# A change to a kernel

A Trainium2 kernel in raw Bass. Each change is traced through the code before it is run; then its result is given, and at the end why.

## The inputs

From the reference program:

~~~python
D_MODEL = 1024
BATCH = 1
SEQ = 256
DEPTH = 1
LRU_WIDTH = D_MODEL // 4
LRU_BLOCKS = 4
LRU_BLOCK_W = LRU_WIDTH // LRU_BLOCKS
LRU_CONV = 4
LRU_C = 8.0
GLA_HEADS = 4
GLA_DV = (D_MODEL // 4) // GLA_HEADS
GLA_DK = GLA_DV // 2
GLA_GATE_RANK = 16
GLA_TAU = 16.0
GLA_CHUNK = 64
MOBA_HEADS = 8
MOBA_DH = (D_MODEL // 2) // MOBA_HEADS
MOBA_BLOCK = 256
MOBA_TOPK = 3
MOBA_Q_CHUNK = 128
REL_BUCKETS = 32
REL_MAX_DIST = 128
D_FF = -(-8 * D_MODEL // (3 * 256)) * 256
GLA_QK_W = GLA_HEADS * GLA_DK
GLA_V_W = GLA_HEADS * GLA_DV
MOBA_W = MOBA_HEADS * MOBA_DH
D_MIX = LRU_WIDTH + GLA_V_W + MOBA_W
IN_SPLITS = (LRU_WIDTH, LRU_WIDTH, GLA_QK_W, GLA_QK_W, GLA_V_W, GLA_GATE_RANK, GLA_V_W, MOBA_W, MOBA_W, MOBA_W)
D_IN = sum(IN_SPLITS)
RMS_EPS = 1e-6
NEG_INF = -1e30
DEPTH_2 = 2
CHUNK = 64
N_A = DEPTH_2 // 2
N_B = DEPTH_2 - N_A
CONV_WIDTH = 3
N_HEADS = 16
HEAD_DIM = D_MODEL // N_HEADS
D_FF_2 = -(-8 * D_MODEL // (3 * 256)) * 256
Q_BLOCK = 128
N_MOD = 6
def setup_inputs(seed=0):
    out = dict(first_inputs(seed))
    for name, value in second_inputs(seed + 1).items():
        if name != "x":
            out[name + "_2"] = value
    return out
def setup_inputs(seed=0):
    import zlib
    import numpy as np
    out = dict(_drawn_inputs(seed))
    spreads = {}
    factors = {'post_mix_norm': 3.05,
     'pre_ffn_norm': 3.246,
     'post_ffn_norm': 4.436,
     'lru_ba': 64.0,
     'lru_bx': 44.181,
     'gla_gate_b': 8.0,
     'gla_norm': 3.808,
     'w_ada_kv_2': 3.003,
     'b_ada_kv_2': 8.0,
     'w_k_2': 4.225,
     'w_f_2': 8.0,
     'b_f_2': 6.888,
     'attn_w_q_2': 4.186}
    for name, (base, spread) in spreads.items():
        noise = np.random.default_rng([zlib.crc32(name.encode()), seed]).standard_normal(out[name].shape)
        drawn = base * np.exp(spread * noise) if base else spread * noise
        out[name] = __import__('jax').numpy.asarray(drawn.astype(out[name].dtype))
    for name, factor in factors.items():
        out[name] = (out[name] * factor).astype(out[name].dtype)
    return out
~~~

## The kernel

This version passes the check below. Parts that the changes do not touch are left out, as marked.

~~~python
import math
import numpy as np
import concourse.bass as bass
from concourse import mybir
from concourse.alu_op_type import AluOpType as ALU
F32 = mybir.dt.float32
F32R = mybir.dt.float32r
BF16 = mybir.dt.bfloat16
ACT = mybir.ActivationFunctionType
AX = mybir.AxisListType
P = 128
S = 256
NT = S // P
D = 1024
KB = D // P
DFF = 2816
COLS = 256
TURNS = DFF // COLS
SLOT = KB * COLS
NRAW, NHL, NADA = 6, 3, 2
AHEAD = 2
RMS_EPS, LN_EPS = 1e-6, 1e-5
DEEPNORM_ALPHA = 4.0 ** 0.25
NEG = -1.0e30
LRU, GLA_V, GLA_QK, RANK, MOBA = 256, 256, 128, 16, 512
OFF = dict(zip(("lru_x", "lru_g", "gq", "gk", "gv", "g_lr", "g_out", "mq", "mk", "mv"),
# ... lines 27 to 29 left out
class Track:
    def __init__(self, nc, engine, name):
        self.engine, self.sem, self.n = engine, nc.alloc_semaphore(name), 0
# ... lines 33 to 36 left out
    def wait(self, *tokens):
        for token in tokens:
            if token is not None:
                self.engine.wait_ge(*token)
def build(nc, t):
    pe, act, dve, pool, sp = nc.tensor, nc.scalar, nc.vector, nc.gpsimd, nc.sync
    PE, AC, DV, PO = (Track(nc, e, n) for e, n in ((pe, "pe_done"), (act, "act_done"), (dve, "dve_done"), (pool, "pool_done")))
    def sb(name, shape, dt=F32):
        return nc.alloc_sbuf_tensor(name, list(shape), dt)
    raw = sb("raw", [P, NRAW, SLOT])
    hi = sb("hi", [P, NHL, SLOT], F32R)
    lo = sb("lo", [P, NHL, SLOT], F32R)
    ada_raw = sb("ada_raw", [P, NADA, SLOT])
    x_res = sb("x_res", [P, NT, D])
    xs_a = sb("xs_a", [P, KB, 2, S], F32R)
    xs_b = sb("xs_b", [P, KB, 2, S], F32R)
    half = sb("half", [P, 2, 2, S])
    WORK = 11264
# ... lines 55 to 61 stand in the diff
    folded = sb("folded", [P, 2, 2, KB])
    ada_cols = sb("ada_cols", [P, 14 * KB])
    c_act = sb("c_act", [P, KB])
    small = sb("small", [P, 160])
    ps = nc.alloc_psum_tensor("ps", [P, 8, 512], F32)
    def view(base, at, *shape):
        n = int(np.prod(shape))
        ap = base[:, at:at + n]
        if len(shape) == 2:
            ap = ap.rearrange("p (a b) -> p a b", a=shape[0])
        if len(shape) == 3:
            ap = ap.rearrange("p (a b c) -> p a b c", a=shape[0], b=shape[1])
        return ap
# ... lines 75 to 81 left out
    free = [[] for _ in range(NRAW)]
    next_place = 0
    loaded, split_next, ada_loaded, ada_next, ada_muls = 0, 0, 0, 0, 0
    def load(source, place=None):
        nonlocal loaded, next_place
        if place is None:
            place, next_place = next_place, (next_place + 1) % NRAW
        for token in free[place]:
            sp.wait_ge(*token)
        s = loaded
        loads[place] += 1
        dst = raw[:, place, :].rearrange("p (k n) -> p k n", k=source.shape[1])
        if source.shape[1] * source.shape[2] < SLOT:
            dst = raw[:, place, :].rearrange("p (k n) -> p k n", k=KB)[:, :, 0:source.shape[2]]
        sp.dma_start(dst, source).then_inc(raw_landed[place], 16)
# ... lines 97 to 104 stand in the diff
            split_next += 1
        h = s % NHL
        act.wait_ge(raw_landed[place], landed)
# ... lines 108 to 113 stand in the diff
        return w.rearrange("(k p) n -> p k n", p=P)[:, :, col:col + n]
    def t_source(w, row):
        return w[row:row + 2 * P, :].rearrange("(k p) n -> p k n", p=P)
    def f_matmuls(h, bank, xs, blocks=2, xs_in=None):
        for b in range(blocks):
            out = ps[:, bank + b, :]
            for k in range(KB):
                w = slice(k * COLS + b * P, k * COLS + b * P + P)
                if xs_in is not None and b == 0 and k % 2 == 0:
# ... lines 123 to 125 left out
                last = pe.matmul(out, hi[:, h, w], xs[:, k, :, :].rearrange("p a n -> p (a n)"),
# ... lines 127 to 129 left out
        return last
    first_block = [None]
    def t_matmuls(h, base, xs, k0, first, final):
        for tb in range(NT):
            tok = slice(tb * P, tb * P + P)
            for k in range(2):
                for half_, (xpart, wpart) in [(a, b) for b in ((0, hi), (0, lo), (1, hi)) for a in range(2)]:
                    w = wpart[:, h, k * D + half_ * 512:k * D + half_ * 512 + 512]
                    start = first and k == 0 and xpart == 0 and wpart is hi
                    stop = final and k == 1 and xpart == 1
                    last = pe.matmul(ps[:, base + 2 * tb + half_, :], xs[:, k0 + k, xpart, tok], w,
                                     start=start, stop=stop, skip_group_check=True)
            if final and tb == 0:
                first_block[0] = PE(last)
        return last
    def v_matmuls(h, bank, xs):
        for tb in range(NT):
            out, tok = ps[:, bank, tb * S:tb * S + S], slice(tb * P, tb * P + P)
            for k in range(KB):
                w = slice(k * COLS, k * COLS + COLS)
                for n, (xpart, wpart) in enumerate(((0, hi), (0, lo), (1, hi))):
                    last = pe.matmul(out, xs[:, k, xpart, tok], wpart[:, h, w],
# ... lines 152 to 163 stand in the diff
    acc = view(work, 0, 7, D)
    def ada_source(w, col, part):
        return w[part * 2 * P:(part + 1) * 2 * P, :].rearrange("(k p) n -> p k n", p=P)[:, :, col:col + D]
    ada_queue = []
    def ada_fill():
        nonlocal ada_loaded
        while ada_queue and ada_loaded < ada_next + NADA:
# ... lines 171 to 173 left out
            pool.dma_start(ada_raw[:, q % NADA, :].rearrange("p (k n) -> p k n", k=2), ada_queue.pop(0)).then_inc(ada_landed[q % NADA], 16)
            ada_loaded += 1
    def ada_multiply(dst, part, q_place, landed, muls):
        dve.wait_ge(ada_landed[q_place], landed)
        for k in range(2):
            w = ada_raw[:, q_place, k * D:(k + 1) * D]
            scalar = c_act[:, 2 * part + k:2 * part + k + 1]
            if part == 0 and k == 0:
                last = dve.tensor_scalar(dst, w, scalar, None, ALU.mult)
            else:
                dve.wait_ge(s_ada_mul, muls + k)
                last = dve.scalar_tensor_tensor(dst, w, scalar, dst, ALU.mult, ALU.add)
            last.then_inc(s_ada_mul, 1)
# ... lines 187 to 195 left out
    def ada_finish(pairs, bank, *after):
        PE.wait((s_ada_mul, ada_muls), *after)
        for n, (chunk, index) in enumerate(pairs):
            for b in range(KB):
                last = pe.matmul(ps[:, bank, n * KB + b:n * KB + b + 1], acc[:, index, b * P:(b + 1) * P], ones[:, 0:1],
                                 start=True, stop=True)
        return pairs, bank, PE(last)
    def ada_columns(summed):
# ... lines 204 to 206 left out
        for n, (chunk, index) in enumerate(pairs):
            kv = row_at["b_ada_kv_2"]
            if chunk < 6:
                bias, at = cols_b[:, 0:48], chunk * KB
            elif chunk < 8:
                bias, at = cols_a[:, kv:kv + 16], (chunk - 6) * KB
            else:
                bias, at = cols_b[:, 48:96], (chunk - 8) * KB
# ... lines 215 to 220 left out
    def diagonal(chunk, scratch, *after):
        PO.wait(*after)
        out = scratch.rearrange("p (a n) -> p a n", a=KB)
        column = ada_cols[:, chunk * KB:(chunk + 1) * KB]
        return PO(pool.tensor_tensor(out, ident[:, None, :].to_broadcast([P, KB, P]),
                                     column[:, :, None].to_broadcast([P, KB, P]), ALU.mult))
    def spread(diagonals, dst, scratch, bank, *after):
        PE.wait(diagonals, *after)
        for b in range(KB):
            last = pe.matmul(ps[:, bank + b // 4, (b % 4) * P:(b % 4) * P + P], ones[:, :], scratch[:, b * P:(b + 1) * P],
                             start=True, stop=True)
        AC.wait(PE(last))
# ... lines 233 to 235 left out
    def small_load(engine, group, dst, src):
        engine.dma_start(dst, src).then_inc(small_landed[group], 16)
# ... lines 238 to 276 left out
    def serial(instruction):
        token = PO(instruction)
        PO.wait(token)
        return token
# ... lines 281 to 290 left out
    row_gain = [view(work, 8 * D + n * D, D) for n in range(3)]
# ... lines 292 to 299 left out
    def rstd(mean_square, dst, eps, scale, *after):
        PO.wait(*after)
        a = PO(pool.tensor_scalar(dst, mean_square, scale, eps, ALU.mult, ALU.add))
        PO.wait(a)
        return PO(pool.tensor_tensor(dst, dst, pow_half[:, 0:dst.shape[1]], ALU.pow))
    def split_into(dst, k, source, ready):
        AC.wait(ready)
        h_ok = AC(act.activation(dst[:, k:k + 2, 0, :], source, ACT.Copy))
        DV.wait(h_ok, ready)
        return DV(dve.tensor_tensor(dst[:, k:k + 2, 1, :], source, dst[:, k:k + 2, 0, :].bitcast(F32), ALU.subtract))
    def turn(source, ready, base, bank_free):
        got = []
        for tb in range(NT):
            PE.wait(ready[tb], *(bank_free if tb == 0 else ()))
            for k in range(KB):
                at = (k % 2) * S + tb * P
# ... lines 316 to 319 left out
    def take(turned, dst, scale, shift=None, *after):
        base, got = turned
        AC.wait(*after)
        DV.wait(*after)
# ... lines 324 to 329 left out
        for j in range(KB // 2):
# ... lines 331 to 344 left out
            hi_ok = AC(act.activation(dst[:, 2 * j:2 * j + 2, 0, :], half[:, h, :, :], ACT.Copy))
            if pending is not None:
                out.append(lower(*pending))
            pending = (j, h, hi_ok, tmp_ok)
        out.append(lower(*pending))
        return out
    def f_sum(bank, done, dst, *dst_free):
        h = next_half()
        AC.wait(done, half_free[h])
        low = AC(act.activation(half[:, h, :, :], ps[:, bank:bank + 2, S:2 * S], ACT.Copy))
        DV.wait(low, *dst_free)
        token = DV(dve.tensor_tensor(dst, ps[:, bank:bank + 2, 0:S], half[:, h, :, :], ALU.add))
        half_free[h] = token
        return token
    def f_sum16(bank, done, dst, *dst_free):
        h = next_half()
        AC.wait(done, half_free[h])
        low = AC(act.activation(half[0:16, h, 0, :], ps[0:16, bank, S:2 * S], ACT.Copy))
        DV.wait(low, *dst_free)
        token = DV(dve.tensor_tensor(dst, ps[0:16, bank, 0:S], half[0:16, h, 0, :], ALU.add))
        half_free[h] = token
        return token
    def closed(done):
        return first_block[0], done
    def tokens_out(base):
        return [ps[:, base + 2 * tb:base + 2 * tb + 2, :].rearrange("p a n -> p (a n)") for tb in range(NT)]
    def add_rms(done, Y, gain, gain_ok, scratch_free=None):
        out, r_ok = [], []
        for tb in range(NT):
            ss, r = stats[:, tb:tb + 1], stats[:, 2 + tb:3 + tb]
            AC.wait(done[tb], scratch_free)
            sq = AC(act.activation(scr[tb], Y[tb], ACT.Square, accum_out=ss))
            r_ok.append(rstd(ss, r, RMS_EPS, 1.0 / D, sq))
        for tb in range(NT):
            DV.wait(r_ok[tb], gain_ok)
# ... lines 380 to 385 stand in the diff
        for tb in range(NT):
            ss, r = stats[:, 4 + tb:5 + tb], stats[:, 6 + tb:7 + tb]
            if on_vector:
                DV.wait(ready[tb])
                sq = DV(dve.scalar_tensor_tensor(scr[tb], x_res[:, tb, :], 1.0, x_res[:, tb, :], ALU.mult, ALU.mult, accum_out=ss))
            else:
                AC.wait(ready[tb])
                sq = AC(act.activation(scr[tb], x_res[:, tb, :], ACT.Square, accum_out=ss))
            r_ok.append(rstd(ss, r, RMS_EPS, 1.0 / D, sq))
        for tb in range(NT):
            DV.wait(r_ok[tb])
            out.append(DV(dve.tensor_scalar(scr[tb], x_res[:, tb, :], stats[:, 6 + tb:7 + tb], None, ALU.mult)))
        return out
    def layer_norm(done, Y, gate, gate_ok, *scratch_free):
        norm = []
        DV.wait(gate_ok, *scratch_free)
        for tb in range(NT):
            DV.wait(done[tb])
            a = DV(dve.tensor_tensor(scr[tb], Y[tb], gate, ALU.mult))
            DV.wait(a)
            total, minus_mean, square, r, shift = (bn_tile[:, tb, n:n + 1] for n in range(5))
            z = DV(dve.scalar_tensor_tensor(scr[tb], x_res[:, tb, :], DEEPNORM_ALPHA, scr[tb], ALU.mult, ALU.add, accum_out=total))
            PO.wait(z)
            AC.wait(PO(pool.tensor_scalar(minus_mean, total, -1.0 / D, None, ALU.mult)))
            sq = AC(act.activation(squares, scr[tb], ACT.Square, bias=minus_mean, accum_out=square))
# ... lines 411 to 416 stand in the diff
            if tb == 0:
                AC.wait(norm[tb])
                out.append(AC(act.activation(scr[tb], scr[tb], ACT.Identity, bias=shift, scale=r)))
            else:
                DV.wait(norm[tb])
                out.append(DV(dve.tensor_scalar(scr[tb], scr[tb], r, shift, ALU.mult, ALU.add)))
        return out, a
    def residual(ready, gain, bias, rows_ok, turned):
        for tb in range(NT):
            PO.wait(ready[tb], rows_ok, turned[1][-1])
            serial(pool.tensor_tensor(scr[tb], scr[tb], gain, ALU.mult))
            token = serial(pool.tensor_tensor(x_res[:, tb, :], scr[tb], bias, ALU.add))
# ... lines 429 to 431 left out
    def fold(n, ln, layer, scale_chunk, after):
# ... lines 433 to 435 left out
        DV.wait(after)
        DV(dve.tensor_tensor(folded[:, n, 0, :], g, sc, ALU.mult))
        c = DV(dve.tensor_tensor(folded[:, n, 1, :], b, sc, ALU.mult))
        DV.wait(c)
        c = DV(dve.tensor_tensor(folded[:, n, 1, :], folded[:, n, 1, :], sh, ALU.add))
        return (lambda k: folded[:, n, 0, k:k + 1]), (lambda k: folded[:, n, 1, k:k + 1]), c
    def row_load(n, source, *after):
        PO.wait(*after)
        flat = bass.AP(tensor=source.tensor, offset=source.offset, ap=[[0, P], [1, D]])
# ... lines 445 to 462 stand in the diff
        neg, total = tile[:, 0:8], tile[:, 8:16]
        for tb, (at, n) in enumerate(QUERY_BLOCKS):
            m = DV(dve.tensor_reduce(neg[:, tb * 4:tb * 4 + 4], probs[:, :, at:at + n], AX.X, ALU.max))
        DV.wait(m)
        m = DV(dve.tensor_scalar(neg, neg, -1.0, None, ALU.mult))
        AC.wait(m)
        for j in range(4):
            for tb, (at, n) in enumerate(QUERY_BLOCKS):
                e = AC(act.activation(probs[:, j, at:at + n], probs[:, j, at:at + n], ACT.Exp,
                                      bias=neg[:, tb * 4 + j:tb * 4 + j + 1], accum_out=total[:, tb * 4 + j:tb * 4 + j + 1]))
        return e, total
# ... lines 474 to 488 stand in the diff
        for j in range(4):
            PE.wait(ready[j])
            for c in range(3):
                tr = pe.transpose(ps[:, 4 + j, c * P:(c + 1) * P], probs[:, j, c * P:(c + 1) * P], ident[:, :])
            AC.wait(PE(tr), *free_)
            last = AC(act.activation(probs_t[:, j, :], ps[:, 4 + j, 0:384], ACT.Copy))
        return last
    def weigh(probs_t, values, dst, k, ready, *after):
        PE.wait(ready, *after)
        for j in range(4):
            out = ps[64 * (j % 2):64 * (j % 2) + 64, 4, (j // 2) * S:(j // 2) * S + S]
            pe.matmul(out, values(0, j), probs_t[:, j, 0:S], start=True, stop=False, skip_group_check=True)
            last = pe.matmul(out[:, P:S], values(1, j), probs_t[:, j, S:S + P], start=False, stop=True, skip_group_check=True)
        return split_into(dst, k, ps[:, 4, :].rearrange("p (a n) -> p a n", a=2), PE(last))
    def values(tile, j0):
        return lambda kb, j: tile[:, kb, 64 * (j0 + j):64 * (j0 + j) + 64]
    def head(tile, j0):
        return lambda j: tile[64 * (j % 2):64 * (j % 2) + 64, (j0 + j) // 2, :]
    bank_free = {0: None, 2: None, 4: None, 6: None}
    which = [0]
    def next_bank(bank):
        if bank is None:
# ... lines 511 to 515 left out
    def project(dst, xs, *dst_free, bank=None, xs_in=None):
        b = next_bank(bank)
        PE.wait(bank_free[b])
        bank_free[b] = f_sum(b, gemm(f_matmuls, b, xs, 2, xs_in), dst, *dst_free)
        return bank_free[b]
    def project16(dst, xs, *dst_free, bank=None, xs_in=None):
        b = next_bank(bank)
        PE.wait(bank_free[b])
        bank_free[b] = f_sum16(b, gemm(f_matmuls, b, xs, 1, xs_in), dst, *dst_free)
        return bank_free[b]
    def project_v(dst, xs, *dst_free):
        b = next_bank(None)
        PE.wait(bank_free[b])
        AC.wait(gemm(v_matmuls, b, xs), *dst_free)
        bank_free[b] = AC(act.activation(dst, ps[:, b, :].rearrange("p (a n) -> p a n", a=NT), ACT.Copy))
# ... lines 531 to 541 left out
    probs, probs_t = view(work, 6144, 4, 384), view(work, 7680, 4, 384)
    gqk, gout, gv, lru_g = (view(work, 9216 + 512 * n, 2, S) for n in range(4))
# ... lines 544 to 546 left out
    ri = view(lent, 1032, 4, S)
    aa, uu, hh, tt = (view(lent, 2056 + 512 * n, 2, S) for n in range(4))
# ... lines 549 to 556 left out
    soft, soft2 = sb("soft", [P, 16]), sb("soft2", [P, 16])
# ... lines 558 to 583 left out
    PO.wait(table_ok)
# ... lines 585 to 587 left out
    serial(pool.affine_select(out=gla_mask, in_=gla_mask, compare_op=ALU.is_ge, fill=0.0, base=0, pattern=[[1, P]],
                              channel_multiplier=-1))
# ... lines 590 to 595 left out
    PO.wait(written)
# ... lines 597 to 604 left out
    bank_free[2] = colsb_ok
    bank_free[4] = bank_free[6] = xs_ready[-1]
    which[0] = 2
# ... lines 608 to 612 left out
    def conv(dst, src, taps, weight, bias, ready, *free_):
        DV.wait(ready, *free_)
# ... lines 615 to 626 left out
    PE.wait(flip_ok, bias_in, bank_free[4])
    for n in range(4):
        last = pe.matmul(ps[:, 4 + n, :], flip, from_last[:, 2 * n:2 * n + 2, :].rearrange("p a n -> p (a n)"), start=True, stop=True)
    AC.wait(PE(last))
    bias_ok = AC(act.activation(moba_bias.rearrange("p a n -> p (a n)"), ps[:, 4:8, :].rearrange("p a n -> p (a n)"), ACT.Copy))
    q_ok = project(mq[:, 0:2, :], xs_a)
# ... lines 633 to 636 left out
    k_ok = project(mk[:, 0:2, :], xs_a)
# ... lines 638 to 644 left out
    s_ok = scores(head(mq, 0), head(mk, 0), None, q_ok, k_ok, c1)
    e_ok = softmax(probs, soft, moba_logits(0), s_ok, bias_ok)
    PO.wait(bias_ok)
    pz = serial(pool.memset(xpad[:, :, 0:3], 0.0))
    lx_ok = project(xpad[:, :, 3:], xs_a, pz)
    p_ok = divide(probs, e_ok)
    AC.wait(c1)
    c2 = AC(act.activation(ee, zz, ACT.Abs)); AC.wait(c2)
    c2 = AC(act.activation(ee, ee, ACT.Exp, scale=-1.0)); AC.wait(c2)
    c2 = AC(act.activation(ee, ee, ACT.Ln, bias=1.0))
    gv_ok = project_v(gv, xs_a)
    pt_ok = turn_probs(probs, probs_t, p_ok)
# ... lines 657 to 660 left out
    q_ok = project(mq[:, 2:4, :], xs_a)
    DV.wait(c2)
    c3 = DV(dve.tensor_scalar(zz, zz, 0.0, 1.0 / 16, ALU.min, ALU.mult)); DV.wait(c3)
    c3 = DV(dve.scalar_tensor_tensor(zz, ee, -1.0 / 16, zz, ALU.mult, ALU.add)); DV.wait(c3, ones_ok)
# ... lines 665 to 668 left out
    k_ok = project(mk[:, 2:4, :], xs_a)
    s_ok = scores(head(mq, 4), head(mk, 4), None, q_ok, k_ok, o_ok)
    e_ok = softmax(probs, soft, moba_logits(1), s_ok, pt_ok)
    v_ok = project_v(mv[:, :, COLS:], xs_a)
    b = next_bank(None)
    PE.wait(xc_ok, wab_in, bank_free[b])
    for n in range(4):
        last = pe.matmul(ps[:, b + n // 2, (n % 2) * S:(n % 2) * S + S], wab[:, n, :], xc[:, n % 2, :], start=True, stop=True)
    gates = PE(last)
    p_ok = divide(probs, e_ok)
# ... lines 679 to 682 left out
    bank_free[b] = ri_ok
# ... lines 684 to 689 left out
    a2 = DV(dve.tensor_scalar(sv(1), sv(0), 2.0, None, ALU.add)); DV.wait(a2)
    a2 = DV(dve.reciprocal(sv(1), sv(1))); PO.wait(a2)
# ... lines 692 to 702 left out
    lg_ok = project(lru_g, xs_a)
    pt_ok = turn_probs(probs, probs_t, p_ok)
    go_ok = project(gout, xs_a)
    o_ok2 = weigh(probs_t, values(mv, 4), xs_b, 6, pt_ok, v_ok)
# ... lines 707 to 715 left out
    AC.wait(p_ok[1], p_ok[3])
    e5 = AC(act.activation(decay, last_cum, ACT.Exp))
    DV.wait(e1, e2, qk_ok, masks_ok, pt_ok)
# ... lines 719 to 724 left out
    PE.wait(kd_ok, qd_ok, o_ok2)
    for h in range(4):
        for pr in range(2):
            n = 2 * h + pr
            last = pe.matmul(ps[:, 4 + n // 4, (n % 4) * P:(n % 4) * P + P], kd[:, h, pr * P:(pr + 1) * P], qd[:, pr * P:(pr + 1) * P],
# ... lines 730 to 732 left out
    for tb in range(NT):
        last = pe.transpose(ps[:, 6, tb * P:(tb + 1) * P], klast[:, tb * P:(tb + 1) * P], ident[:, :])
    kt = PE(last)
    AC.wait(kt, kl_ok)
    klt_ok = AC(act.activation(klast_t, ps[:, 6, 0:S].rearrange("p (a n) -> p a n", a=NT), ACT.Copy))
    DV.wait(at_ok)
    for n in range(2):
        am_ok = DV(dve.tensor_tensor(attn[:, 4 * n:4 * n + 4, :], ps[:, 4 + n, :].rearrange("p (a n) -> p a n", a=4),
                                     gla_mask[:, None, :].to_broadcast([P, 4, P]), ALU.mult))
    PE.wait(klt_ok, gv_ok)
    kv_bank = ((6, 0), (7, 0), (6, S))
    for c in range(3):
        rows = slice(64 * (c % 2), 64 * (c % 2) + 64)
        bank, at = kv_bank[c]
        last = pe.matmul(ps[:, bank, at:at + S], klast_t[rows, c // 2, :], gv[rows, c // 2, :], start=True, stop=True)
    kv_ok = PE(last)
    kvs = [ps[:, bank, at:at + S] for bank, at in kv_bank]
    PE.wait(o_ok, bank_free[0], bank_free[2])
# ... lines 751 to 754 left out
    for c in (1, 2):
        f0 = DV(dve.scalar_tensor_tensor(state[:, c, :], state[:, c - 1, :], decay[:, c:c + 1], kvs[c], ALU.mult, ALU.add)); DV.wait(f0)
# ... lines 757 to 760 left out
    for b in range(2):
        w_ok = AC(act.activation(tt[:, b, :], ri[:, b, :], ACT.Tanh, scale=sv(3)[:, b:b + 1]))
    PO.wait(w_ok)
    b1 = PO(pool.tensor_scalar(aa, tt, -1.0, 1.0, ALU.mult, ALU.add))
    DV.wait(w_ok, kt)
    b2 = DV(dve.tensor_scalar(hh, tt, 1.0, None, ALU.add)); DV.wait(b2, b1)
    b3 = DV(dve.tensor_scalar(tt, tt, 1e-30, None, ALU.max))
    b4 = DV(dve.reciprocal(hh, hh)); DV.wait(b4)
    a_ok = DV(dve.tensor_tensor(aa, aa, hh, ALU.mult))
    AC.wait(b3)
    rt = AC(act.activation(tt, tt, ACT.Sqrt))
    PO.wait(ri_ok)
    b7 = serial(pool.tensor_tensor(xc, xc, ri[:, 2:4, :], ALU.mult))
    DV.wait(rt, a_ok)
    b5 = DV(dve.scalar_tensor_tensor(uu, tt, 2.0, hh, ALU.mult, ALU.mult)); DV.wait(b5)
    b6 = DV(dve.memset(uu[:, :, 0:1], 1.0)); DV.wait(b6, b7)
    b8 = DV(dve.tensor_tensor(uu, uu, xc, ALU.mult)); DV.wait(b8)
    PE.wait(st_ok, am_ok)
    first = True
    for hp in range(2):
        for c in range(1, 4):
            pe.matmul(ps[:, 4, hp * S + c * CHUNK:hp * S + (c + 1) * CHUNK], state[:, c - 1, hp * P:(hp + 1) * P],
                      qd[:, c * CHUNK:(c + 1) * CHUNK], start=first, stop=False, skip_group_check=True)
            first = False
    for h in range(4):
        for pr in range(2):
            last = pe.matmul(ps[64 * (h % 2):64 * (h % 2) + 64, 4, (h // 2) * S + pr * P:(h // 2) * S + (pr + 1) * P],
                             gv[:, pr, 64 * h:64 * h + 64], attn[:, 2 * h + pr, :], start=False, stop=True, skip_group_check=True)
    og = PE(last)
# ... lines 790 to 812 stand in the diff
    g4 = DV(dve.tensor_scalar(osq, ps[:, 5, :].rearrange("p (a n) -> p a n", a=2), 1.0 / 64, RMS_EPS, ALU.mult, ALU.add))
    AC.wait(g4)
    g5 = AC(act.activation(osq, osq, ACT.Sqrt))
    PO.wait(g9)
    g10 = serial(pool.tensor_tensor(gsig, gsig, gout, ALU.mult))
    DV.wait(g5)
    g6 = DV(dve.reciprocal(osq, osq))
    DV.wait(g1, g10)
    for b in range(2):
        g8 = DV(dve.scalar_tensor_tensor(oo[:, b, :], oo[:, b, :], col("gla_norm", b), gsig[:, b, :], ALU.mult, ALU.mult))
    DV.wait(g6, g8)
    g11 = DV(dve.tensor_tensor(oo, oo, osq, ALU.mult))
    gla_ok = split_into(xs_b, 2, oo, g11)
    PE.wait(lru_ok)
    gemm(t_matmuls, 0, xs_b, 0, False, False)
    for place in (3, 4, 5):
        free[place] = [lru_ok, og]
    next_place = 3
    names = ("gate_low", "gate_sum", "gate_sig", "silu_ok", "up_low", "up_sum", "h_ok", "h_hi", "h_lo")
    F = {n: nc.alloc_semaphore("ffn_" + n) for n in names}
    hs = xs_b[:, :, :, :].rearrange("p (u k) a n -> p u k a n", u=4)[:, 0:2]
    gg = view(work, 6 * D, 2, 2, S)
    sig = view(work, 7 * D, 2, S)
# ... lines 836 to 840 left out
    def feed_forward(number, weights, x_ok, y_free, scr_free, ada=None, ada_col=0):
        nonlocal loaded, next_place, split_next, gemm_next, ada_loaded, ada_next, ada_muls
        w_gate, w_up, w_down, s0, p0 = weights
        base = number * TURNS
        assert s0 == gemm_next
        wg = w_gate.rearrange("(k p) n -> p k n", p=P)
        wu = w_up.rearrange("(k p) n -> p k n", p=P)
        def gate_part(turn_, s):
            for d, before in enumerate(("gate_sum", "up_sum")):
# ... lines 850 to 852 left out
                f_matmuls((s[0] + d) % NHL, 2 * d, xs_a, 2, x_ok if turn_ is 0 and d == 0 else None).then_inc(s_used, 1)
        def hidden(turn_, s, u):
            n = turn_ + (base + 1)
            for d, name in enumerate(("gate", "up")):
                act.wait_ge(s_used, s[1] + d + 1)
                if turn_ is not 0:
                    act.wait_ge(F[name + "_sum"], base + turn_)
                act.activation(half[:, d, :, :], ps[:, 2 * d:2 * d + 2, S:2 * S], ACT.Copy).then_inc(F[name + "_low"], 1)
                dve.wait_ge(F[name + "_low"], n)
                if turn_ is not 0:
                    dve.wait_ge(F["h_lo"], base + turn_)
                dve.tensor_tensor(gg[:, d, :, :], ps[:, 2 * d:2 * d + 2, 0:S], half[:, d, :, :], ALU.add).then_inc(F[name + "_sum"], 1)
                if d == 0:
                    yield
                    act.wait_ge(F["gate_sum"], n)
                    act.activation(sig, gg[:, 0, :, :], ACT.Sigmoid).then_inc(F["gate_sig"], 1)
# ... lines 869 to 873 left out
            dve.tensor_tensor(gg[:, 1, :, :], gg[:, 0, :, :], gg[:, 1, :, :], ALU.mult).then_inc(F["h_ok"], 1)
            yield
            act.wait_ge(F["h_ok"], n)
            act.activation(hs[:, u, :, 0, :], gg[:, 1, :, :], ACT.Copy).then_inc(F["h_hi"], 1)
            dve.wait_ge(F["h_hi"], n)
            dve.tensor_tensor(hs[:, u, :, 1, :], gg[:, 1, :, :], hs[:, u, :, 0, :].bitcast(F32), ALU.subtract).then_inc(F["h_lo"], 1)
            yield
        def down_part(turn_, s, u):
            pe.wait_ge(s_lo, s[1] + 1)
            pe.wait_ge(F["h_lo"], turn_ + (base + 1))
            t_matmuls(s[0] % NHL, 4, hs[:, u], 0, False, False).then_inc(s_used, 1)
        s = (s0, s0)
        while split_next < s0 + AHEAD:
            split()
# ... lines 888 to 894 stand in the diff
        place_of = lambda n: (n - s0 + p0) % NRAW
        count = {place_of(loop_s + n): 16 * (loads[place_of(loop_s + n)] + 1) for n in range(6)}
        split(loop_s, place_of(loop_s), count[place_of(loop_s)], loop_s)
        parts = hidden(0, s, 0)
        for _ in range(4):
            next(parts)
        iterations = (TURNS - 1) // 2
        for token in [token for place in free for token in place if token[0] is not s_lo]:
            sp.wait_ge(*token)
        with nc.Fori(0, iterations, 1) as i:
            s_reg = i * 6 + loop_s
            for n in range(6):
                turn_col = (i * 2 + (1 + n // 3)) * COLS
                place = place_of(loop_s + n)
# ... lines 909 to 913 left out
                sp.dma_start(raw[:, place, :].rearrange("p (k n) -> p k n", k=src.shape[1]), src).then_inc(raw_landed[place], 16)
            for v in range(2):
# ... lines 916 to 918 left out
                parts = hidden(turn_, s, u)
                def split_at(n):
                    n += 3 * v
                    place = place_of(loop_s + n)
                    split(loop_s + n, place, i * 16 + count[place] + 16 * (n // 6), s_reg + n)
                def ada_at(part):
                    if ada is not None:
                        q = ada_next + part
                        src = ada[part * 2 * P:(part + 1) * 2 * P, bass.ds(i * D + ada_col, D)].rearrange("(k p) n -> p k n", p=P)
# ... lines 928 to 939 left out
                next(parts)
                if ada is not None:
                    next(ada_parts[0])
                split_at(3)
                next(parts)
                next(parts)
                if ada is not None:
                    next(ada_parts[1])
                next(parts)
# ... lines 949 to 952 left out
        split_next = loaded + 1
        gemm_next += 2 + 6 * iterations
        if ada is not None:
            ada_loaded += 4 * iterations
            ada_next += 4 * iterations
            ada_muls += 8 * iterations
        for place in range(NRAW):
            free[place] = [(s_lo, loaded)]
        next_place = place_of(loaded)
# ... lines 962 to 974 stand in the diff
    turned = turn(scr, ready, 4, [g4])
    xs_ready = take(turned, xs_a, lambda k: col("pre_ffn_norm", k))
    rows_ok = row_load(0, t["post_ffn_norm"][0], y_read)
    feed_forward(0, ffn, xs_ready, None, None, t["w_ada_2"][0], D)
    conv_in = t["conv_w_in_2"][0]
    for j in range(4):
        for third in (1, 2, 0):
            load(f_source(conv_in, third * D + j * COLS))
    for n in range(4):
        load(t_source(t["conv_w_out_2"][0], n * 2 * P))
    ada_queue += [ada_source(w, c, part) for w, c in ((t["w_ada_kv_2"], 0), (t["w_ada_kv_2"], D)) for part in range(4)]
    done = last_down(0)
    sums = ada_finish([(c, c) for c in range(3)], 0, (F["up_sum"], TURNS))
    Y = tokens_out(4)
    ready = add_rms(done, Y, row_gain[0], rows_ok)
    mods = ada_columns(sums)
    half_free[0] = half_free[1] = (F["up_sum"], TURNS)
    turned = turn([x_res[:, tb, :] for tb in range(NT)], ready, 0, [mods])
    xs_ready = take(turned, xs_a, acol(1), acol(0), mods)
    which[0] = 0
    bank_free.update({0: xs_ready[0], 2: xs_ready[-1], 4: ready[-1], 6: ready[-1]})
    cpad, cc_, vv_, bb_ = view(work, 6 * D, 2, S + 2), view(work, 6 * D + 520, 2, S), view(work, 6 * D + 1032, 2, S), view(work, 6 * D + 1544, 2, S)
    PO.wait(ready[-1], mods)
    pz = serial(pool.memset(cpad[:, :, 0:2], 0.0))
    ada_fill()
    diag_ok = diagonal(2, row_gain[2])
    mixed, step, mixed_j = None, 0, []
    for j in range(4):
        c_ok = project(cc_, xs_a, mixed, mods, bank=0 if j == 0 else None, xs_in=xs_ready if j == 0 else None)
        ada_step(step // 4, step % 4)
        if j == 2:
            gate_ok = spread(diag_ok, row_gain[1], row_gain[2], 4, ready[-1])
        v_ok = project(vv_, xs_a, mixed)
        PO.wait(c_ok, v_ok, mixed)
        u_ok = serial(pool.tensor_tensor(cpad[:, :, 2:], cc_, vv_, ALU.mult))
        b_ok = project(bb_, xs_a, mixed)
        cv = conv(cc_, cpad, 3, lambda n, b: col("conv_w_2", 8 * n + 2 * j + b), None, u_ok)
        PO.wait(b_ok, cv)
        m_ok = PO(pool.tensor_tensor(bb_, bb_, cc_, ALU.mult))
        ada_step((step + 1) // 4, (step + 1) % 4)
        mixed = split_into(xs_b, 2 * j, bb_, m_ok)
        step += 2
        mixed_j.append(mixed)
    rows_ok = [row_load(0, t["ln1_g_2"][0], mixed), row_load(2, t["ln1_b_2"][0], gate_ok)]
    ffn = ffn_load(t["ffn_w_gate_2"][0], t["ffn_w_up_2"][0], t["ffn_w_down_2"][0])
# ... lines 1020 to 1026 stand in the diff
    scale, shift, f_ok = fold(0, "ln1", 0, 4, mods)
    turned = turn(scr, ready, 0, [mods, bank_free[0], bank_free[2]])
    sums = ada_finish([(6, 0), (7, 1)], 4, y_read)
    xs_ready = take(turned, xs_a, scale, shift, f_ok)
    mods = ada_columns(sums)
    PO.wait(*rows_ok)
    res_ok = residual(ready, row_gain[0], row_gain[2], None, turned)
    rows_ok = row_load(0, t["ln2_g_2"][0], res_ok)
    diag_ok = diagonal(5, row_gain[2], mods)
    feed_forward(1, ffn, xs_ready, mods, res_ok, t["w_ada_2"][1])
# ... lines 1037 to 1041 left out
    for n, src in enumerate(fox):
        load(src, (n + 1) % 3)
    gate_ok = spread(diag_ok, row_gain[1], row_gain[2], 0, (F["gate_sum"], 2 * TURNS))
    rows_ok = [rows_ok, row_load(2, t["ln2_b_2"][0], gate_ok)]
    done = last_down(1)
    PE.wait(gate_ok)
    sums = ada_finish([(8, 1), (9, 2), (10, 3)], 0)
    ready, y_read = layer_norm(done, Y, row_gain[1], gate_ok)
    mods = ada_columns(sums)
    scale, shift, f_ok = fold(0, "ln2", 0, 7, mods)
    scale2, shift2, f_ok = fold(1, "ln2", 0, 9, mods)
    half_free[0] = half_free[1] = (F["up_sum"], 2 * TURNS)
    turned = turn(scr, ready, 4, [y_read])
    xs_ready = take(turned, xs_b, scale, shift, f_ok)
    PO.wait(*rows_ok)
    res_ok = residual(ready, row_gain[0], row_gain[2], None, turned)
    kT = view(lent, 0, KB, S)
# ... lines 1059 to 1065 stand in the diff
    causal = scr[1][:, 0:384]
    serial(pool.memset(causal, 0.0))
    serial(pool.affine_select(out=causal[:, 0:P], in_=causal[:, 0:P], compare_op=ALU.is_ge, fill=NEG, base=0, pattern=[[-1, P]],
                              channel_multiplier=1))
    causal_ok = serial(pool.affine_select(out=causal[:, P:], in_=causal[:, P:], compare_op=ALU.is_ge, fill=NEG, base=P,
                                          pattern=[[-1, S]], channel_multiplier=1))
    ada_fill()
    PE.wait(mods)
    for n in range(4):
        PE.wait(xs_ready[n])
        v_done = gemm(t_matmuls, 0, xs_b, 2 * n, n == 0, n == 3)
# ... lines 1077 to 1082 left out
    v_ok2 = AC(act.activation(vN[:, 1, :], V[1], ACT.Copy))
    bank_free.update({0: v_ok, 2: v_ok2, 4: q_ready[-1], 6: q_ready[-1]})
    zf_ok = project16(zf, xs_b, mods, bank=4)
    k_ok0 = project(kT[:, 0:2, :], xs_b, lent_free, bank=6)
    DV.wait(zf_ok)
    c1 = DV(dve.tensor_scalar(zf, zf, b_f, None, ALU.add))
    AC.wait(c1)
    c2 = AC(act.activation(ef, zf, ACT.Abs)); AC.wait(c2)
    c2 = AC(act.activation(ef, ef, ACT.Exp, scale=-1.0)); AC.wait(c2)
    c2 = AC(act.activation(ef, ef, ACT.Ln, bias=1.0))
# ... lines 1093 to 1110 stand in the diff
        return DV(dve.tensor_scalar(qT[g], qT[g], DH ** -0.5, None, ALU.mult))
# ... lines 1112 to 1118 stand in the diff
    PE.wait(c5, bank_free[4])
    for tb in range(NT):
# ... lines 1121 to 1162 stand in the diff
    ffn = ffn_load(t["ffn_w_gate_2"][1], t["ffn_w_up_2"][1], t["ffn_w_down_2"][1])
    sums = ada_finish([(13, 6)], 5, pt_ok)
    DV.wait(sums[2])
    PE.wait(o_ok3)
    done = closed(fox_output(3))
    ready, y_read = layer_norm(done, tokens_out(0), row_gain[1], gate_ok, res_ok)
    scale, shift, f_ok = fold(0, "ln1", 1, 12, late_mods)
    mods = ada_columns(sums)
    turned = turn(scr, ready, 4, [mods])
    xs_ready = take(turned, xs_a, scale, shift, f_ok)
    PO.wait(*rows_ok)
    res_ok = residual(ready, row_gain[0], row_gain[2], None, turned)
    PE.wait(y_read)
    rows_ok = row_load(0, t["ln2_g_2"][1], res_ok)
    diag_ok = diagonal(13, row_gain[2], mods)
    feed_forward(2, ffn, xs_ready, xs_ready[-1], res_ok)
    gate_ok = spread(diag_ok, row_gain[1], row_gain[2], 0, (F["gate_sum"], 3 * TURNS))
    rows_ok = [rows_ok, row_load(2, t["ln2_b_2"][1], gate_ok)]
    PE.wait(gate_ok)
    done = last_down(2)
    ready, y_read = layer_norm(done, tokens_out(4), row_gain[1], gate_ok, res_ok)
# ... lines 1184 to 1186 left out
    for tb in range(NT):
        DV.wait(ready[tb])
        token = DV(dve.tensor_tensor(scr[tb], scr[tb], row_gain[0], ALU.mult))
        DV.wait(token)
        token = DV(dve.tensor_tensor(scr[tb], scr[tb], row_gain[2], ALU.add))
# ... lines 1192 to 1199 left out
def bucket_onehot():
    n = 255 - np.arange(S)
    nf = np.maximum(n, 1).astype(np.float32)
# ... lines 1203 to 1223 left out
~~~

## The check

Each version is built for the chip and then run in the instruction-level simulator with its race detector on. The run must end, and the outputs must be finite and agree with the reference within bounds. A version can fail by a data race, a semaphore race, a deadlock, NaN or inf, wrong values, a read of memory that it has not written, or a refusal by the build. The simulator fills memory that was never written with NaN and refuses most reads of bytes that still belong to an earlier tile. The race detector takes semaphore waits and drains, with what follows from them, as order. Queue order serves between TensorE's matmuls and transposes, except in the row-tile case below; on another engine it does not order a compute instruction's write after an earlier compute instruction's read, whatever the distance. It also counts as data races, when nothing orders them, two engines on one PSUM bank and 32-partition quadrant, reads included; two matmuls from different row tiles of one tiling mode into one bank and quadrant; and two Pool instructions in which different Q7 cores both read or both write the same 16 partitions, the cores being counted from each operand's start partition. A wait on an engine's compute instruction covers its earlier compute instructions. Most reads of SBUF or PSUM bytes last written under another tensor's name are refused, padding included.

## Change 1, to the kernel above

~~~diff
--- before.py
+++ after.py
@@ -55,7 +55,7 @@
     work = sb("work", [P, WORK])
     ident = sb("ident", [P, P])
     ones = sb("ones", [P, P])
-    zeros16 = sb("zeros16", [P, 512], BF16)
+    zeros16 = sb("zeros16", [P, P], BF16)
     cols_a = sb("cols_a", [P, 88])
     cols_b = sb("cols_b", [P, 96])
     cols_c = sb("cols_c", [P, 64])
@@ -97,8 +97,10 @@
         where[s] = (place, 16 * loads[place])
         free[place] = [(s_lo, s + 1)]
         loaded += 1
-    def split(s=None, place=None, landed=None, s_value=None):
+    held = []
+    def split(s=None, place=None, landed=None, s_value=None, hold=False):
         nonlocal split_next
+        assert not held
         if s is None:
             s = s_value = split_next
             place, landed = where[s]
@@ -108,6 +110,13 @@
         if s >= NHL:
             act.wait_ge(s_used, s_value - NHL + 1)
         act.activation(hi[:, h, :], raw[:, place, :], ACT.Copy).then_inc(s_hi, 1)
+        held.append((h, place, s_value))
+        if not hold:
+            lower_held()
+    def lower_held():
+        if not held:
+            return
+        h, place, s_value = held.pop()
         dve.wait_ge(s_hi, s_value + 1)
         dve.tensor_tensor(lo[:, h, :], raw[:, place, :], hi[:, h, :].bitcast(F32), ALU.subtract).then_inc(s_lo, 1)
     def f_source(w, col, n=COLS):
@@ -152,12 +161,12 @@
                                      start=(k == 0 and n == 0), stop=(k == KB - 1 and n == 2))
         return last
     gemm_next = 0
-    def gemm(kind, *args):
+    def gemm(kind, *args, hold=False):
         nonlocal gemm_next
         s = gemm_next
         gemm_next += 1
         while split_next <= min(s + AHEAD, loaded - 1):
-            split()
+            split(hold=hold and split_next == s + AHEAD)
         pe.wait_ge(s_lo, s + 1)
         kind(s % NHL, *args).then_inc(s_used, 1)
         return (s_used, s + 1)
@@ -380,6 +389,7 @@
             a = DV(dve.scalar_tensor_tensor(scr[tb], Y[tb], stats[:, 2 + tb:3 + tb], gain, ALU.mult, ALU.mult))
             DV.wait(a)
             out.append(DV(dve.tensor_tensor(x_res[:, tb, :], x_res[:, tb, :], scr[tb], ALU.add)))
+        lower_held()
         return out
     def normed(ready, on_vector=False):
         out, r_ok = [], []
@@ -411,6 +421,7 @@
             norm.append(rstd(square, r, LN_EPS, 1.0 / D, sq))
             PO.wait(norm[-1])
             norm[-1] = PO(pool.tensor_tensor(shift, minus_mean, r, ALU.mult))
+        lower_held()
         out = []
         for tb in range(NT):
             total, minus_mean, square, r, shift = (bn_tile[:, tb, n:n + 1] for n in range(5))
@@ -445,18 +456,27 @@
         with nc.allow_non_contiguous_dma(reason="one row on all partitions"):
             return small_load(pool, 9 + n, row_gain[n], flat)
     QUERY_BLOCKS = ((0, P), (P, S))
-    def scores(q, k, minus_f=None, *after):
+    HEAD_ORDER = (1, 2, 3, 0)
+    def scores(q, k, minus_f=None, *after, bank_4=None):
         PE.wait(*after)
-        for j in range(4):
-            for tb, (at, n) in enumerate(QUERY_BLOCKS):
-                out = ps[:, 4 + j, at:at + n]
-                last = pe.matmul(out, q(j)[:, tb * P:tb * P + P], k(j)[:, 0:n], start=True, stop=(minus_f is None))
-                if minus_f is not None:
-                    last = pe.matmul(out, minus_f[0](j), minus_f[1][:, 0:n], start=False, stop=True)
-        return PE(last)
+        done = {}
+        for j in HEAD_ORDER:
+            if j == 0:
+                PE.wait(bank_4)
+            if minus_f is not None:
+                pick, parts = minus_f
+                for n in range(2):
+                    pe.matmul(ps[:, 4 + j, 0:P + S], pick(j), parts[n], start=(n == 0), stop=False, skip_group_check=True)
+            for at, n in QUERY_BLOCKS:
+                tb = at // P
+                last = pe.matmul(ps[:, 4 + j, at:at + n], q(j)[:, tb * P:tb * P + P], k(j)[:, 0:n], start=(minus_f is None), stop=True,
+                                 skip_group_check=True)
+            done[j] = PE(last)
+        return done
     def softmax(probs, tile, logits, done, *free_):
-        DV.wait(done, *free_)
-        for j in range(4):
+        DV.wait(*free_)
+        for j in HEAD_ORDER:
+            DV.wait(done[j])
             for tb, (at, n) in enumerate(QUERY_BLOCKS):
                 read = DV(logits(j, tb, probs[:, j, at:at + n], ps[:, 4 + j, at:at + n]))
         DV.wait(read)
@@ -474,15 +494,11 @@
     def divide(probs, summed):
         e, total = summed
         DV.wait(e)
-        r = DV(dve.reciprocal(total, total))
-        PO.wait(r)
-        DV.wait(r)
+        DV.wait(DV(dve.reciprocal(total, total)))
         out = []
         for j in range(4):
-            engine, track = (dve, DV) if j < 2 else (pool, PO)
             for tb, (at, n) in enumerate(QUERY_BLOCKS):
-                ok = track(engine.tensor_scalar(probs[:, j, at:at + n], probs[:, j, at:at + n],
-                                                total[:, tb * 4 + j:tb * 4 + j + 1], None, ALU.mult))
+                ok = DV(dve.tensor_scalar(probs[:, j, at:at + n], probs[:, j, at:at + n], total[:, tb * 4 + j:tb * 4 + j + 1], None, ALU.mult))
             out.append(ok)
         return out
     def turn_probs(probs, probs_t, ready, *free_):
@@ -790,23 +806,24 @@
     out_gla = ps[:, 4, :].rearrange("p (a n) -> p a n", a=2)
     for b in range(2):
         h_ok = DV(dve.tensor_tensor_scan(hh[:, b, :], aa[:, b, :], uu[:, b, :], 0.0, ALU.mult, ALU.add))
-    PO.wait(lg_ok, w_ok, rt, b5)
-    serial(pool.tensor_tensor(tt, lru_g, lru_g, ALU.mult))
-    serial(pool.tensor_scalar(tt, tt, 0.044715, 1.0, ALU.mult, ALU.add))
-    k1 = serial(pool.tensor_tensor(tt, tt, lru_g, ALU.mult))
-    AC.wait(k1, go_ok, klt_ok, am_ok)
-    k2 = AC(act.activation(tt, tt, ACT.Sigmoid, scale=2.0 * math.sqrt(2.0 / math.pi)))
-    gsig = view(work, 7936 + 512, 2, S)
-    g9 = AC(act.activation(gsig, gout, ACT.Sigmoid))
-    AC.wait(og)
+    gg_ = ri[:, 0:2, :]
+    PO.wait(lg_ok, w_ok)
+    serial(pool.tensor_tensor(gg_, lru_g, lru_g, ALU.mult))
+    serial(pool.tensor_scalar(gg_, gg_, 0.044715, 1.0, ALU.mult, ALU.add))
+    k1 = serial(pool.tensor_tensor(gg_, gg_, lru_g, ALU.mult))
+    AC.wait(og, am_ok)
     g2 = AC(act.activation(osq, out_gla, ACT.Square))
     g1 = AC(act.activation(oo, out_gla, ACT.Copy))
     PE.wait(g2, masks_ok)
     g3 = PE(pe.matmul(ps[:, 5, :], head_ones, osq.rearrange("p a n -> p (a n)"), start=True, stop=True))
+    AC.wait(k1, go_ok, klt_ok)
+    k2 = AC(act.activation(gg_, gg_, ACT.Sigmoid, scale=2.0 * math.sqrt(2.0 / math.pi)))
+    gsig = view(work, 7936 + 512, 2, S)
+    g9 = AC(act.activation(gsig, gout, ACT.Sigmoid))
     PO.wait(k2)
-    k3 = serial(pool.tensor_tensor(tt, tt, lru_g, ALU.mult))
+    k3 = serial(pool.tensor_tensor(gg_, gg_, lru_g, ALU.mult))
     DV.wait(k3, h_ok)
-    k4 = DV(dve.tensor_tensor(hh, hh, tt, ALU.mult))
+    k4 = DV(dve.tensor_tensor(hh, hh, gg_, ALU.mult))
     lru_ok = split_into(xs_b, 0, hh, k4)
     gemm(t_matmuls, 0, xs_b, 6, False, False)
     DV.wait(g3)
@@ -888,7 +905,7 @@
         gate_part(0, s)
         PE.wait(y_free)
         for n in range(4):
-            pe.matmul(ps[:, 4 + n, :], zeros16[:, 0:P], zeros16[:, :], start=True, stop=False, skip_group_check=True)
+            pe.matmul(ps[:, 4 + n, :], zeros16[:, :], zeros16[:, 0:1].to_broadcast([P, 512]), start=True, stop=False, skip_group_check=True)
         AC.wait(x_ok[-1])
         DV.wait(x_ok[-1], scr_free)
         loop_s = s0 + 2
@@ -962,13 +979,13 @@
         load(t_source(w_down, DFF - COLS))
     def last_down(number):
         pe.wait_ge(F["h_lo"], (number + 1) * TURNS)
-        return closed(gemm(t_matmuls, 4, hs[:, (TURNS - 1) % 2], 0, False, True))
+        return closed(gemm(t_matmuls, 4, hs[:, (TURNS - 1) % 2], 0, False, True, hold=True))
     rows_ok = row_load(0, t["post_mix_norm"][0], table_ok, gla_ok)
     ffn = ffn_load(t["w_ffn_gate"][0], t["w_ffn_up"][0], t["w_ffn_down"][0])
     ada_step(0, 2)
     ada_step(0, 3)
     PE.wait(gla_ok)
-    done = closed(gemm(t_matmuls, 0, xs_b, 2, False, True))
+    done = closed(gemm(t_matmuls, 0, xs_b, 2, False, True, hold=True))
     ready = add_rms(done, Y, row_gain[0], rows_ok, gla_ok)
     y_read = ready[-1]
     ready = normed(ready)
@@ -1020,7 +1037,7 @@
     PE.wait(gate_ok, ready[-1])
     for n in range(4):
         PE.wait(mixed_j[n])
-        done = closed(gemm(t_matmuls, 4, xs_b, 2 * n, n == 0, n == 3))
+        done = closed(gemm(t_matmuls, 4, xs_b, 2 * n, n == 0, n == 3, hold=(n == 3)))
     sums = ada_finish([(c, c) for c in range(3, 6)], 0, bank_free[0])
     ready, y_read = layer_norm(done, Y, row_gain[1], gate_ok, mixed)
     mods = ada_columns(sums)
@@ -1059,7 +1076,11 @@
     qT = [view(lent, 2048 + 512 * n, 2, S) for n in range(4)]
     vN = view(lent, 4096, NT, D)
     probs, probs_t = view(work, 0, 4, 384), view(work, 1536, 4, 384)
-    zf, ef, ff, nf = (view(work, 3 * D + S * n, S)[0:16, :] for n in range(4))
+    zf, ef, one, ff = (view(work, 3 * D + S * n, S)[0:16, :] for n in range(4))
+    minus_f_tile = sb("minus_f", [16, 2, 384], F32R)
+    minus_f = [minus_f_tile[:, n, :] for n in range(2)]
+    pick = sb("pick", [16, 16], F32R)
+    pick_ok = AC(act.activation(pick[:, :], ident[0:16, 0:16], ACT.Copy))
     f_cols = small[:, 32:64]
     lent_free = (s_lo, fox_base)
     ada_queue += [ada_source(t["w_ada_2"][1], 5 * D, part) for part in range(4)]
@@ -1093,18 +1114,27 @@
     DV.wait(c1, c2)
     c3 = DV(dve.tensor_scalar(zf, zf, 0.0, None, ALU.min)); DV.wait(c3)
     c3 = DV(dve.tensor_tensor(zf, zf, ef, ALU.subtract)); DV.wait(c3)
-    c4 = DV(dve.memset(nf, 1.0)); DV.wait(c4)
-    c5 = DV(dve.tensor_tensor_scan(ff, nf, zf, 0.0, ALU.mult, ALU.add)); DV.wait(c5)
-    nf_ok = DV(dve.tensor_scalar(nf, ff, -1.0, None, ALU.mult))
+    c4 = DV(dve.memset(one, 1.0)); DV.wait(c4)
+    c5 = DV(dve.tensor_tensor_scan(ff, one, zf, 0.0, ALU.mult, ALU.add)); DV.wait(c5)
+    AC.wait(c5)
+    for n in range(2):
+        at, size = QUERY_BLOCKS[n]
+        h_ok = AC(act.activation(minus_f[0][:, at:at + size], ff[:, 0:size], ACT.Copy, scale=-1.0))
+    DV.wait(h_ok)
+    for n in range(2):
+        at, size = QUERY_BLOCKS[n]
+        nf_ok = DV(dve.scalar_tensor_tensor(minus_f[1][:, at:at + size], ff[:, 0:size], -1.0, minus_f[0][:, at:at + size].bitcast(F32),
+                                            ALU.mult, ALU.subtract))
     def fox_logits(g):
         def write(j, tb, out, s_):
             h = 4 * g + j
             c = causal[:, P:] if tb else causal[:, 0:P]
             return dve.scalar_tensor_tensor(out, s_, f_cols[:, tb * 16 + h:tb * 16 + h + 1], c, ALU.add, ALU.add)
         return write
-    def fox_scores(g, *after):
-        s_ok = scores(head(qT[g], 0), head(kT, 4 * g), (lambda j: ident[0:16, 4 * g + j:4 * g + j + 1].to_broadcast([16, P]), nf), *after)
-        return softmax(probs, soft, fox_logits(g), s_ok, causal_ok)
+    def fox_scores(g, *after, bank_4=None):
+        done = scores(head(qT[g], 0), head(kT, 4 * g), (lambda j: pick[:, 4 * g + j:4 * g + j + 1].to_broadcast([16, P]), minus_f),
+                      *after, bank_4=bank_4)
+        return done[0], softmax(probs, soft, fox_logits(g), done, causal_ok)
     def fox_query(g):
         ok = project(qT[g], xs_a)
         DV.wait(ok)
@@ -1112,7 +1142,7 @@
     def fox_keys(j):
         return project(kT[:, 2 * j:2 * j + 2, :], xs_b)
     def fox_output(n):
-        return gemm(t_matmuls, 0, xs_b, 2 * n, n == 0, n == 3)
+        return gemm(t_matmuls, 0, xs_b, 2 * n, n == 0, n == 3, hold=(n == 3))
     PE.wait(q_ready[-1])
     q_ok = fox_query(0)
     k_ok = fox_keys(1)
@@ -1121,42 +1151,42 @@
         last = pe.transpose(ps[:, 4, tb * 16:tb * 16 + 16], ff[:, tb * P:(tb + 1) * P], ident[0:16, 0:16])
     DV.wait(PE(last))
     fc_ok = DV(dve.tensor_copy(f_cols, ps[:, 4, 0:32]))
-    e_ok = fox_scores(0, q_ok, fc_ok, causal_ok, nf_ok, k_ok0, bank_free[6])
+    _, e_ok = fox_scores(0, q_ok, pick_ok, nf_ok, k_ok0, bank_free[6], bank_4=fc_ok)
+    p_ok = divide(probs, e_ok)
     q_ok = fox_query(1)
-    p_ok = divide(probs, e_ok)
     k_ok2 = fox_keys(2)
     pt_ok = turn_probs(probs, probs_t, p_ok)
     k_ok3 = fox_keys(3)
     AC.wait(k_ok3)
     o_ok0 = weigh(probs_t, values(vN, 0), xs_b, 0, pt_ok, v_ok, v_ok2)
-    e_ok = fox_scores(1, q_ok, k_ok, o_ok0)
+    _, e_ok = fox_scores(1, q_ok, k_ok, pt_ok, bank_4=o_ok0)
+    p_ok = divide(probs, e_ok)
     sums = ada_finish([(11, 4), (12, 5)], bank_of_next(), bank_free[bank_of_next()])
     bank_free[bank_of_next()] = late_mods = ada_columns(sums)
     diag_ok = diagonal(10, row_gain[2], res_ok)
     q_ok2 = fox_query(2)
     DV.wait(res_ok)
     ada_step(6, 0)
-    p_ok = divide(probs, e_ok)
     q_ok3 = fox_query(3)
     ada_step(6, 1)
     pt_ok = turn_probs(probs, probs_t, p_ok, o_ok0)
     gate_ok = spread(diag_ok, row_gain[1], row_gain[2], 2, q_ok2, q_ok3)
     o_ok1 = weigh(probs_t, values(vN, 4), xs_b, 2, pt_ok)
-    e_ok = fox_scores(2, q_ok2, k_ok2, o_ok1)
+    _, e_ok = fox_scores(2, q_ok2, k_ok2, pt_ok, bank_4=o_ok1)
+    p_ok = divide(probs, e_ok)
     PE.wait(gate_ok, q_ok3)
     fox_output(0)
-    p_ok = divide(probs, e_ok)
     fox_output(1)
     ada_step(6, 2)
     pt_ok = turn_probs(probs, probs_t, p_ok, o_ok1)
     o_ok2 = weigh(probs_t, values(vN, 8), xs_b, 4, pt_ok)
-    e_ok = fox_scores(3, q_ok3, k_ok3, o_ok2)
+    last_scores, e_ok = fox_scores(3, q_ok3, k_ok3, pt_ok, bank_4=o_ok2)
+    p_ok = divide(probs, e_ok)
     fox_output(2)
     ada_step(6, 3)
-    p_ok = divide(probs, e_ok)
     pt_ok = turn_probs(probs, probs_t, p_ok, o_ok2)
     o_ok3 = weigh(probs_t, values(vN, 12), xs_b, 6, pt_ok)
-    free[3] = free[4] = [e_ok[0]]
+    free[3] = free[4] = [last_scores]
     free[5] = [o_ok3]
     next_place = 3
     rows_ok = [row_load(0, t["ln1_g_2"][1], res_ok), row_load(2, t["ln1_b_2"][1], gate_ok)]
~~~

### Trace

1. Hunks in order.
- `zeros16` shrinks from 512 to 128 bf16 columns.
- `split` gains `hold`. `lower_held` issues the DVE half of a split (`s_hi`, `s_lo`, `lo`).
- `gemm` passes `hold` for the split of slot s + 2.
- `add_rms` and `layer_norm` call `lower_held()`.
- `scores` takes heads 1, 2, 3, 0 on banks 5, 6, 7, 4, with a separate `bank_4` wait, the gate term first and one token per head. `softmax` waits per head.
- `divide` moves wholly to DVE.
- The LRU gelu moves from `tt` to `gg_ = ri[:, 0:2, :]`, and the GLA square and copy come earlier.
- The accumulator-opening matmul reads a broadcast zero column.
- `last_down`, the mix output, the conv output and `fox_output(3)` hold.
- New tensors `minus_f` and `pick` (F32R); `nf` is gone and `ff` moves to the fourth view.
- Fox calls: waits on `pt_ok`, `bank_4=...`, `divide` earlier, `free[3]` and `free[4]` on `last_scores`.

2. Space. Per partition: `raw` 49152, `hi` and `lo` 49152, `ada_raw` 16384, `x_res` 8192, `xs_a` and `xs_b` 32768, `half` 4096, `work` 45056, in all 204800 bytes. `ident`, `ones`, the three `cols_*`, `folded`, `ada_cols`, `c_act`, `small`, `soft`, `soft2` add 3392, giving 208192. Old `zeros16` makes 209216. The change takes off 768 and adds 3072 + 64, giving 211584. The Trainium skill (SBUF) gives about 208 KiB usable. That leaves about 1,200 bytes for allocations in left-out lines, so the full total cannot be formed. No overflow is shown.

3. Does a hold ever meet `assert not held`? For the mix gemm, the next calls are `add_rms` and its `lower_held()`. For `last_down(0)`, `ada_finish` lies between and calls no `split`. The conv output, `last_down(1)` and `fox_output(3)` reach `layer_norm` with only matmuls, waits or `ada_finish` between. In `last_down(2)`, `min(s + AHEAD, loaded - 1)` bounds the loop; with no later load nothing is held. Closed.

4. Can the hold starve its own gemm? Gemm s waits for `s_lo >= s + 1`; the held split would bring `s_lo` to s + 3. Its ACT copy waits for `s_used >= s`, met by earlier gemms, and its raw DMA waits for the tokens in `free[place]`, all from earlier work: an older occupant's `s_lo`, or `lru_ok` and `og`, or `last_scores`. `add_rms` needs only `done`, ACT and Pool results, none of which needs s + 3. No cycle. The write of `lo[h]` comes after `s_hi`, whose ACT copy waited for the last matmul on that slot.

5. `zeros16[:, 0:1].to_broadcast([P, 512])` reads a column inside the 128-column tensor with step 0, a legal free-dimension pattern. It supplies 512 zeros for one bank. The initialising line is left out.

6. Gelu in `ri[:, 0:2, :]`. The printed reader of those halves is `act.activation(tt[:, b, :], ri[:, b, :], ACT.Tanh...)`, token `w_ok`; `PO.wait(lg_ok, w_ok)` covers it. `b7` reads halves 2:4. `k4` reads `gg_` after `k3`, and `lru_ok` follows `k4` before places 3 to 5 are released. The Pool steps are `serial`. `AC.wait(og, am_ok)` precedes the read of bank 4. The bank 5 matmul waits for `g2`, hence for `am_ok`, the DVE reader of bank 5. The addresses of `osq` and `oo` are left out.

7. `divide`. `DV.wait(DV(dve.reciprocal(total, total)))` orders the reciprocal before its scalar reads, and `DV.wait(e)` covers the exponentials. Each `turn_probs` head waits for `ready[j]`. Closed.

8. Gate term. The first F32R matmul has `start=True` over columns 0:384, setting the bits; the second adds the low part. The q·k matmuls at 0:128 and 128:384 have `start=False` and add. `minus_f[1]` is -ff - hi, the remainder of -ff. `h_ok` and `nf_ok` precede the use: `DV.wait(h_ok)`, then PE waits for `nf_ok` and `pick_ok`. Bits and sums agree.

9. Later fox rounds. `scores` waits for `pt_ok`: ACT has evacuated banks 5 to 7 and the transposes have read `probs`. Bank 4 waits for the `weigh` result. DVE writes `probs` after `done[1]`, which follows `pt_ok`. `last_scores` is `done[0]`, the last head in `HEAD_ORDER`, so it covers every read of `qT` and `kT`. Closed.

10. Round 0 and `f_cols`. The writer is `fc_ok = DV(dve.tensor_copy(f_cols, ps[:, 4, 0:32]))`. The reader is `dve.scalar_tensor_tensor(out, s_, f_cols[:, tb * 16 + h:tb * 16 + h + 1], c, ...)`. Which wait stands between them? Before the change, `fc_ok` was in `*after` of `scores`: PE waited for it before every matmul, and `DV.wait(done)` carried it back to DVE. Now the call is `fox_scores(0, q_ok, pick_ok, nf_ok, k_ok0, bank_free[6], bank_4=fc_ok)`.

11. By hand, PE waits for `q_ok`, `pick_ok`, `nf_ok`, `k_ok0`, `bank_free[6]`. The DVE tokens among them all come from instructions issued before the `fc_ok` copy. PE then runs heads 1, 2, 3 and yields `done[1]`, `done[2]`, `done[3]`. Only at `if j == 0: PE.wait(bank_4)` does it wait for `fc_ok`. DVE runs `DV.wait(causal_ok)`, a Pool token from long before, then `DV.wait(done[1])`, then reads column 1 of `f_cols` for tb = 0 and column 17 for tb = 1. None of these waits implies `fc_ok`.

12. Could queue order close it? The check takes waits and drains as order and, for compute instructions, grants queue order only between TensorE's matmuls and transposes, except in the row-tile case. The Trainium skill (VectorE) says the per-op DRAIN does not make a same-engine read-after-write safe, and names a [P,1] scalar operand read stale when no semaphore stands between. Here the copy is the DVE instruction directly before the first logits instruction. Heads 2 and 3 are uncovered too; only head 0 is ordered, through `done[0]`. Nothing closes the suspicion.

13. Does the bank 4 split hurt elsewhere in round 0? The copy reads bank 4 while PE writes banks 5 to 7, which are other banks, and head 0 waits. No PSUM conflict is added. `causal` is covered by `DV.wait(*free_)`.

14. Weighing. The unordered `f_cols` write and read are present in every schedule, since the wait chain lacks the edge altogether. Space is a lesser risk, because left-out allocations decide it. Holds, gelu, divide and the accumulation arithmetic close. The forecast is a data race on `f_cols` at the first fox softmax.

Verdict before the run: it fails with a data race (chance of passing: 8 in 100).

### Result

The version failed with a data race.

~~~text
RaceCondition: Single-core race (core 0)
READ(ada_cols) without proper synchronization with prior op WRITE(ada_cols) which is DVE instruction #513, but this READ is only synchronized with DVE instructions through #509.
Prior Instruction I-4147 : DVE TensorTensor out=[dt.float32@ada_cols_set+80:[[112, 128], [1, 8]]] in=[dt.float32@ps_set+16:[[4096, 128], [1, 8]], dt.float32@cols_b_set+64:[[96, 128], [1, 8]]] op=AluOpType.add  update:S[dve_done]++1
Current Instruction I-4941 :  PL TensorTensor wait:S[pool_done]>=100 out=[dt.float32@work_set+10240:[[11264, 128], [1, 1024]]] in=[dt.float32@ident_set:[[128, 128], [0, 8], [1, 128]], dt.float32@ada_cols_set+80:[[112, 128], [1, 8], [0, 128]]] op=AluOpType.mult  update:S[pool_done]++1
~~~

## Trying a fix

The reader, I-4941, is the Pool multiply in `diagonal(10, row_gain[2], res_ok)`: `ada_cols+80` is chunk 10 times `KB`. The writer, I-4147, is DVE #513 in `ada_columns` for the pairs (8,1), (9,2), (10,3); its token is `mods`. Pool knows DVE only through #509, and `res_ok` is its own token. Formerly the first fox `divide` ran `PO.wait(r)` on a later DVE reciprocal, which covered #513. The change removed that line, so Pool lacks order after #513, and naming `mods` in the diagonal gives it; restoring Pool in `divide` would undo the move to DVE. The same slip, a wait formerly supplied by another call, stands at `f_cols` (steps 10 to 12): `fc_ok` now gates only head 0, while DVE reads `f_cols` for head 1 first. DVE needs its own wait there.

~~~diff
--- before.py
+++ after.py
@@ -1152,4 +1152,5 @@
     DV.wait(PE(last))
     fc_ok = DV(dve.tensor_copy(f_cols, ps[:, 4, 0:32]))
+    DV.wait(fc_ok)
     _, e_ok = fox_scores(0, q_ok, pick_ok, nf_ok, k_ok0, bank_free[6], bank_4=fc_ok)
     p_ok = divide(probs, e_ok)
@@ -1164,5 +1165,5 @@
     sums = ada_finish([(11, 4), (12, 5)], bank_of_next(), bank_free[bank_of_next()])
     bank_free[bank_of_next()] = late_mods = ada_columns(sums)
-    diag_ok = diagonal(10, row_gain[2], res_ok)
+    diag_ok = diagonal(10, row_gain[2], res_ok, mods)
     q_ok2 = fox_query(2)
     DV.wait(res_ok)
~~~

`mods` still names the token for chunks 8 to 10, since the later columns are kept in `late_mods`, so Pool now waits for #513. `DV.wait(fc_ok)` orders the copy before every logits read, and PE may still start heads 1 to 3 early. Both waits name earlier work, so neither makes a cycle, and no space is added. The remaining risk is another Pool access that leaned on the old `divide` wait in left-out lines, or a value error not yet reached. Chance of passing: 82 in 100.

The patched version passed the check.

The run confirms that the patched version passes the check; it was not run on a chip. The patch cures the fault: `mods` gives Pool the missing order, and `DV.wait(fc_ok)` stands just before the reads that need it. No part of the change is given up, and heads 1 to 3 may still start before the copy. No run tested either hunk alone, so the `f_cols` hunk rests on the code. That `mods` covers the add rests on the left-out end of `ada_columns`.

## Why change 1 failed

The check takes waits as order, and a wait on an engine's compute instruction covers its earlier compute instructions. So one wait on a later reciprocal, in a helper with another purpose, had protected the unchanged diagonal. A chip is exposed too: the Trainium skill (architecture) says that engines synchronise only through semaphores and calls unsynchronised access a real hazard. Whether stale columns would actually be read there is not run.

The trace in hindsight. Right outcome by a wrong cause: the trace blamed `f_cols`, the message names `ada_cols`.

Steps 10 to 12 decided it. Their missing edge is visible in the print, and the patched version adds `DV.wait(fc_ok)` for it. The message does not report it; likely Pool's early read stopped the run first.

The "Closed" of step 7 is false: it checks only DVE and `turn_probs`, not what Pool lost with the wait.

Step 14 is false where it says that `divide` closes; nothing shown counts against the accumulation arithmetic it lists beside it. Its forecast of the race "on `f_cols` at the first fox softmax" is not the race that the message reports.

Step 4, "needs only `done`, ACT and Pool results": `add_rms` also waits for `gain_ok`, a row-load DMA token.

Step 2's 211584 recounts correctly; its doubt about space is settled by the run. Step 5 rested on a left-out initialiser; the patched version passes with that line as it stands.

To carry over. When a change removes a wait or moves it later, as it may when work leaves an engine, find which later reads and writes were ordered only through that wait. Look on that engine and on those that wait for it, even in unchanged calls such as `diagonal(10, ...)`.
